# Hybrid transformer layer: branched attention, gated recurrence, convolutional gated feed-forward

A Trainium2 kernel in Tile, and a series of changes to it. Each change is traced through the code, then its result is given.

The kernel normalises 512 tokens, modulates them, and keeps them transposed in eight `hT` tiles, each value split into a high and a low `F32R` part so that `mm3` sums three products. Weights arrive through `loads` in a fixed order: `issue` starts one load ahead into two `raw` slots, and `next_parts` or `take` hands out pieces. Large tensors share 32 `gran` slots of one tag, and every matmul result takes one of eight single-bank `psum` slots. `emit` interleaves Python generators by their fraction of steps done, which fixes the order of the code; Tile tracks each tile's readers and writers and places the semaphores. After attention and the gated recurrence, the output projections, a second modulation, a short convolution and the feed-forward finish the layer.

## The inputs

The reference program's inputs, by name, type and shape:

~~~text
x: float32 [1, 512, 1024]
c: float32 [1, 1024]
positions: int32 [1, 512]
w_ada: float32 [1, 1024, 6144]
b_ada: float32 [1, 6144]
norm1_g: float32 [1, 1024]
w_in: float32 [1, 1024, 3352]
lb_logits: float32 [2, 512]
hg_norm_g: float32 [1, 128]
q_norm_g: float32 [1, 64]
k_norm_g: float32 [1, 3, 64]
pe_cmp: float32 [1, 2, 32, 64]
w_cmp1: float32 [1, 2, 2048, 256]
w_cmp2: float32 [1, 2, 256, 64]
w_out: float32 [1, 1024, 1024]
norm2_g: float32 [1, 1024]
w_up: float32 [1, 1024, 5632]
conv_w: float32 [1, 3, 5632]
conv_b: float32 [1, 5632]
w_down: float32 [1, 2816, 1024]
~~~

## The kernel

This version passes the check below. Parts that the changes do not touch are left out, as marked.

~~~python
from contextlib import ExitStack
import numpy as np
import concourse.bass as bass
import concourse.tile as tile
from concourse import mybir
from concourse._compat import with_exitstack
F32 = mybir.dt.float32
F32R = mybir.dt.float32r
BF16 = mybir.dt.bfloat16
I32 = mybir.dt.int32
AF = mybir.ActivationFunctionType
ALU = mybir.AluOpType
AX = mybir.AxisListType
PSUM = bass.MemoryType.PSUM
P = 128
T = 512
NT = T // P
D = 1024
KT = D // P
FF = 2816
NFF = FF // P
EPS = 1e-6
NEG = -1e30
HD = 64
NCMP = 31
LEVELS = (1, 2, 4, 8, 16, 32, 64)
C_IDENT = 0
C_LMASK = 128
C_CMASK = C_LMASK + 64 * len(LEVELS)
C_CAUS = C_CMASK + NT * 32
C_BLK = C_CAUS + P
C_INV = C_BLK + 4
C_ANY = C_INV + 8
C_COLS = C_ANY + NT
ROPE_INV = [1.0, 0.1939227432012558, 0.03760603070259094, 0.007292664609849453,
# ... lines 36 to 56 left out
def hybrid_layer_kernel(ctx: ExitStack, tc: tile.TileContext, d: dict, out: bass.AP, dbg=None):
    nc = tc.nc
    ve, sc, gp, pe, sp = nc.vector, nc.scalar, nc.gpsimd, nc.tensor, nc.sync
    cst = ctx.enter_context(tc.tile_pool(name="cst", bufs=1))
    gran = ctx.enter_context(tc.tile_pool(name="gran", bufs=32))
    wp = ctx.enter_context(tc.tile_pool(name="wp", bufs=2))
    tp = ctx.enter_context(tc.tile_pool(name="tp", bufs=2))
    sm = ctx.enter_context(tc.tile_pool(name="sm", bufs=4))
    psum = ctx.enter_context(tc.tile_pool(name="psum", bufs=8, space=PSUM))
    ctx.enter_context(tc.manual_schedule())
    uid = [0]
    def nm(s):
        uid[0] += 1
        return f"{s}_{uid[0]}"
    def G(shape, dt=F32, s="g"):
        return gran.tile([P] + list(shape), dt, tag="g", name=nm(s))
    def PS(s="ps"):
        return psum.tile([P, 512], F32, tag="b", name=nm(s))
    def TMP(shape, dt=F32, tag="tmp"):
        n = 1
        for a in shape[1:]:
            n *= a
        if n > 256:
            return tp.tile(shape, dt, tag="t2", name=nm(tag), bufs=8)
        return tp.tile(shape, dt, tag="t1", name=nm(tag), bufs=4)
    def SM(shape, tag, dt=F32):
        return sm.tile(shape, dt, tag=tag, name=nm(tag))
    def f32(ap):
        return ap.bitcast(F32)
    def split(hi, lo, src, eng=None):
        sc.copy(hi, src)
        (eng or ve).tensor_tensor(lo, src, f32(hi), ALU.subtract)
    def mm3(o, ah, al, bh, bl, start, stop):
        pe.matmul(o, ah, bh, start=start, stop=False, skip_group_check=True)
        pe.matmul(o, ah, bl, start=False, stop=False, skip_group_check=True)
        pe.matmul(o, al, bh, start=False, stop=stop, skip_group_check=True)
    def dump(name, ap):
        if dbg is not None:
            o = nc.dram_tensor("dbg_" + name, ap.shape, F32, kind="ExternalOutput").ap()
            sp.dma_start(o, f32(ap))
            dbg.append(name)
    def emit(*streams):
        st = [[0, max(n, 1), g] for g, n in streams]
        while st:
            e = min(st, key=lambda e: e[0] / e[1])
            e[0] += 1
            try:
                next(e[2])
            except StopIteration:
                st.remove(e)
    def chain(*gens):
        for g in gens:
            yield from g
    x_view = d["x"].rearrange("b (i p) c -> p (b i) c", p=P)
    ada_view = d["w_ada"].rearrange("b (k p) c -> p (b k) c", p=P)
    win_view = d["w_in"].rearrange("b (k p) c -> p (b k) c", p=P)
    wo_view = d["w_out"].rearrange("b (k p) c -> p (b k) c", p=P)
    wu_view = d["w_up"].rearrange("b (k p) c -> p (b k) c", p=P)
    wd_view = d["w_down"].rearrange("b (k p) c -> p (b k) c", p=P)
    w1_view = d["w_cmp1"].rearrange("b v (m p) c -> p (b v) m c", p=P)
    out_view = out.rearrange("b (i p) c -> p (b i) c", p=P)
    def load(name, shape, *pieces):
        return name, shape, pieces
    def cols256(name, view, col, k0=0, nk=KT):
        return load(name, [nk, 256], (slice(None), view[:, k0:k0 + nk, col:col + 256]))
    loads = [load("q0", [4, 512], (slice(None), win_view[:, 0:4, 2048:2560])),
             load("q4", [4, 512], (slice(None), win_view[:, 4:8, 2048:2560])),
             cols256("ks", win_view, 2816), cols256("kw", win_view, 3072)]
    loads.append(cols256("hq0", win_view, 0))
    for k0 in (0, 4):
        loads.append(load(f"a{k0}", [4, 280], ((slice(None), slice(None), slice(0, 256)),
                                               win_view[:, k0:k0 + 4, 2560:2816]),
                          ((slice(None), slice(None), slice(256, 280)), win_view[:, k0:k0 + 4, 3328:3352])))
    loads += [cols256("hf1", win_view, 768), cols256("hq1", win_view, 256)]
    loads += [load(f"w1{m}", [2, 4, 256], *[((slice(None), b), w1_view[:, b, 4 * m:4 * m + 4, :])
                                            for b in range(2)]) for m in range(4)]
    loads += [cols256(f"hv{p}", win_view, 1024 + 256 * p) for p in range(2)]
    loads += [cols256(f"hg{p}", win_view, 1536 + 256 * p) for p in range(2)]
    loads += [cols256(f"on{q}", wo_view, 256 * q, 4, 4) for q in range(4)]
    loads += [load(f"oh{r}", [2, D], (slice(None), wo_view[:, 2 * r:2 * r + 2])) for r in range(2)]
    for f in range(NFF):
        loads.append(load(f"up{f}", [2, KT, P], *[((slice(None), s), wu_view[:, :, s * FF + f * P:s * FF + (f + 1) * P])
                                                  for s in range(2)]))
    for half in range(2):
        for k0 in range(0, NFF, 4):
            nk = min(4, NFF - k0)
            loads.append(load(f"dn{half}_{k0}", [nk, 512],
                              (slice(None), wd_view[:, k0:k0 + nk, half * 512:half * 512 + 512])))
    issued = []
    def issue():
        if len(issued) < len(loads):
            name, shape, pieces = loads[len(issued)]
            raw = wp.tile([P] + shape, F32, tag="raw", name=nm("raw"))
            for sl, src in pieces:
                sp.dma_start(raw[sl], src)
            issued.append(raw)
    taken = [0]
    def take(name):
        i = taken[0]
        assert loads[i][0] == name, (loads[i][0], name)
        while len(issued) < min(i + 2, len(loads)):
            issue()
        taken[0] += 1
        return issued[i]
    def parts(raw, eng=None):
        hi = wp.tile(list(raw.shape), F32R, tag="whi", name=nm("whi"))
        lo = wp.tile(list(raw.shape), F32R, tag="wlo", name=nm("wlo"))
        split(hi, lo, raw, eng)
        return hi, lo
# ... lines 166 to 181 left out
    ahead_raw = []
    def next_parts(more=True):
        if not ahead:
            piece()
        w = ahead.pop(0)
        if more:
            piece()
        return w
    crow = cst.tile([8, P], F32, name="crow")
    sp.dma_start(crow, d["c"].rearrange("b (k p) -> (b k) p", p=P))
    cb = cst.tile([P, C_COLS], F32, name="cb")
    sc.dma_start(cb, d["consts"])
    ident = cb[:, C_IDENT:C_IDENT + P]
    vrow = cst.tile([72, P], F32, name="vrow")
# ... lines 196 to 199 left out
    ada = []
    def load_ada():
        k = len(ada)
        r = []
        for s in range(2):
            t = G([KT, P], s="ada")
            sp.dma_start(t, ada_view[:, :, s * D + k * P:s * D + (k + 1) * P])
            r.append(t)
        ada.append(r)
    load_ada()
    xs = []
    for i in range(NT):
        xi = G([D], s="x")
        sp.dma_start(xi, x_view[:, i, :])
        xs.append(xi)
    raw_f = []
    def load_f():
        r = len(raw_f)
        t = G([4, 256], s="rawf")
        sp.dma_start(t, win_view[:, 4 * r:4 * r + 4, 512:768])
        raw_f.append(t)
    issue()
    load_f()
    load_ada()
    load_ada()
    load_f()
    load_ada()
    posi = cst.tile([P, NT], I32, name="posi")
    sp.dma_start(posi, d["positions"].rearrange("b (i p) -> p (b i)", p=P))
    gains = cst.tile([P, 4, HD], F32, name="gains")
    sp.dma_start(gains[:, 0], d["q_norm_g"][0].partition_broadcast(P))
    sp.dma_start(gains[:, 1:4], d["k_norm_g"][0].partition_broadcast(P))
    ones = cst.tile([P, P], F32, name="ones")
    ve.memset(ones, 1.0)
    mhalf = cst.tile([P, 16], F32, name="mhalf")
# ... lines 235 to 237 left out
    csig = cst.tile([P, 8], F32, name="csig")
    sc.activation(csig, vps[:, 0:8], AF.Tanh, scale=0.5)
    cs = cst.tile([P, 8], F32, name="cs")
    ve.scalar_tensor_tensor(cs, csig, 1.0, vps[:, 0:8], ALU.add, ALU.mult)
    ve.tensor_scalar(cs, cs, 0.5, None, ALU.mult)
    pe.transpose(vps[:, 8:80], vrow, ident[0:72, 0:72])
    vt = cst.tile([P, 72], F32, name="vt")
    ve.tensor_copy(vt, vps[:, 8:80])
    bsc1 = cst.tile([P, 8], F32, name="bsc1")
    ve.tensor_scalar(bsc1, vt[:, 8:16], 1.0, None, ALU.add)
    ss1 = cst.tile([P, NT], F32, name="ss1")
    rs1 = cst.tile([P, NT], F32, name="rs1")
    def rstd(o, s, scale, eps):
        n = s.shape[-1]
        ve.tensor_scalar(o, s, scale, eps, ALU.mult, ALU.add)
        gp.tensor_tensor(o, o, mhalf[:, 0:n], ALU.pow)
    xnT = [G([2, T], s="xnT") for _ in range(4)]
    def xn_flip(i):
        for half in range(2):
            ps = PS()
            for k in range(4):
                kk = half * 4 + k
                pe.transpose(ps[:, k * P:(k + 1) * P], xs[i][:, kk * P:(kk + 1) * P], ident)
            for e in range(2):
                src = ps[:, e * 256:e * 256 + 256].rearrange("p (k t) -> p k t", k=2)
                ve.tensor_copy(xnT[2 * half + e][:, :, i * P:(i + 1) * P], src)
    a1 = cst.tile([P, 8], F32, name="a1")
    sh1 = cst.tile([P, 8], F32, name="sh1")
    hT = []
    def ada_dve(k):
# ... lines 268 to 275 left out
        if k:
            gp.tensor_tensor(raw, raw, cs.unsqueeze(2).to_broadcast([P, KT, P]), ALU.mult)
            for w in (4, 2):
                gp.tensor_tensor(raw[:, 0:w], raw[:, 0:w], raw[:, w:2 * w], ALU.add)
    def ada_pe(k, adc):
        raw = ada[k][0]
        if k == 0:
            for j in range(KT):
                pe.matmul(adc[:, 0:1], raw[:, j], cs[:, j:j + 1], start=(j == 0), stop=(j == KT - 1))
        else:
            for j in range(2):
                pe.matmul(adc[:, 0:1], raw[:, j], ones[:, 0:1], start=(j == 0), stop=(j == 1))
        raw = ada[k][1]
        for j in (6, 7):
            pe.matmul(adc[:, 1:2], raw[:, j], cs[:, j:j + 1], start=(j == 6), stop=False)
        for j in range(2):
            pe.matmul(adc[:, 1:2], raw[:, j], ones[:, 0:1], start=False, stop=(j == 1))
    def h_tile(k, adc):
        ve.tensor_tensor(sh1[:, k:k + 1], adc[:, 0:1], vt[:, k:k + 1], ALU.add)
        ve.scalar_tensor_tensor(a1[:, k:k + 1], adc[:, 1:2], bsc1[:, k:k + 1], vt[:, 48 + k:49 + k],
                                ALU.add, ALU.mult)
        h = G([2, T], F32R, s="hT")
        xk = xnT[k // 2][:, k % 2]
        sc.activation(xk, xk, AF.Identity, bias=sh1[:, k:k + 1], scale=a1[:, k:k + 1])
        split(h[:, 0], h[:, 1], xk)
        hT.append(h)
    def first_weights(k):
        if k % 4 == 0:
            rq[0] = take(f"q{k}") if k else issued[0]
            if k == 0:
                taken[0] = 1
        w = G([2, 512], F32R, s="wq")
        split(w[:, 0], w[:, 1], rq[0][:, k % 4])
        if k % 2 == 0:
            wf[0] = G([2, 2, 256], F32R, s="wf")
            split(wf[0][:, 0], wf[0][:, 1], raw_f[k // 4][:, k % 4:k % 4 + 2])
        return w, wf[0]
# ... lines 313 to 315 left out
    accf = [PS("accf") for _ in range(2)]
    adcs = [PS("adc")]
    ada_dve(0)
    ada_pe(0, adcs[0])
    for i in range(NT):
        sq = TMP([P, D], BF16, tag="sq")
        sc.activation(sq, xs[i], AF.Square, accum_out=ss1[:, i:i + 1])
        rstd(rs1[:, i:i + 1], ss1[:, i:i + 1], 1.0 / D, EPS)
        if i:
            ve.tensor_scalar(xs[i - 1], xs[i - 1], rs1[:, i - 1:i], None, ALU.mult)
            if i > 1:
                xn_flip(i - 2)
    xn_flip(2)
    ve.tensor_scalar(xs[3], xs[3], rs1[:, 3:4], None, ALU.mult)
    xn_flip(3)
    h_tile(0, adcs[0])
    w, wfk = first_weights(0)
    for k in range(KT):
        h = hT[k]
        if k + 1 < KT:
            ada_dve(k + 1)
            while len(ada) < min(k + 5, KT):
                load_ada()
            if k == 1:
                issue()
            wn = first_weights(k + 1)
        for i in range(NT):
            sl = slice(i * P, (i + 1) * P)
            mm3(accq[i], h[:, 0, sl], h[:, 1, sl], w[:, 0], w[:, 1], k == 0, k == KT - 1)
            if i == 1 and k + 1 < KT:
                adc = adcs[0][:, 2 * k + 2:2 * k + 4]
                ada_pe(k + 1, adc)
                h_tile(k + 1, adc)
        for j in range(2):
            sl = slice(j * P, (j + 1) * P)
            mm3(accf[j], wfk[:, 0, k % 2, sl], wfk[:, 1, k % 2, sl], h[:, 0], h[:, 1], k == 0, k == KT - 1)
        if k + 1 < KT:
            w, wfk = wn
    identr = cst.tile([P, P], F32R, name="identr")
    identb = cst.tile([P, P], BF16, name="identb")
    causb = cst.tile([P, P], BF16, name="causb")
    gp.tensor_copy(identb, ident)
    gp.tensor_copy(causb, cb[:, C_CAUS:C_CAUS + P])
    sc.copy(identr, ident)
    bsc2 = cst.tile([P, 8], F32, name="bsc2")
    ve.tensor_scalar(bsc2, vt[:, 32:40], 1.0, None, ALU.add)
    lbv = cst.tile([P, 4], F32, name="lbv")
    ve.tensor_tensor(lbv, vt[:, 64:68], vt[:, 68:72], ALU.subtract)
    sc.activation(lbv, lbv, AF.Tanh, scale=0.5)
    fc1 = cst.tile([P, 4], F32, name="fc1")
    ve.tensor_scalar(fc1, lbv, 0.25, 0.75, ALU.mult, ALU.add)
    fc2 = cst.tile([P, 4], F32, name="fc2")
    ve.tensor_scalar(fc2, lbv, -0.25, 0.25, ALU.mult, ALU.add)
    fc2n = cst.tile([P, 4], F32, name="fc2n")
    ve.tensor_scalar(fc2n, fc2, -1.0, None, ALU.mult)
    def proj_tok(res, more=True):
        a = [PS("pt") for _ in range(2)]
        for r in range(2):
            hi, lo = next_parts(more or r == 0)
            for i in range(NT):
                sl = slice(i * P, (i + 1) * P)
                o = a[i // 2][:, i % 2 * 256:i % 2 * 256 + 256]
                for kk in range(4):
                    k = 4 * r + kk
                    mm3(o, hT[k][:, 0, sl], hT[k][:, 1, sl], hi[:, kk], lo[:, kk],
                        k == 0 and i % 2 == 0, k == KT - 1)
                if r == 1 and i % 2:
                    res(i // 2, a[i // 2])
                yield
    def proj_T(res, more=True):
        for j in range(2):
            a = PS("pT")
            hi, lo = next_parts(more or j == 0)
            for k in range(KT):
                mm3(a, hi[:, k], lo[:, k], hT[k][:, 0], hT[k][:, 1], k == 0, k == KT - 1)
                if k % 2 == 1:
                    if k == KT - 1:
                        res(j, a)
                    yield
    sn = cst.tile([P, NT, 8], F32, name="sn")
    co = cst.tile([P, NT, 8], F32, name="co")
    ctab = G([NT, 4, HD], s="ctab")
    stab = cst.tile([P, NT, 4, 16], F32, name="stab")
    hgg = cst.tile([P, P], F32, name="hgg")
    sp.dma_start(hgg, d["hg_norm_g"][0].partition_broadcast(P))
    def rope_tables():
# ... lines 402 to 404 left out
        posf = cst.tile([P, NT], F32, name="posf")
        ve.tensor_copy(posf, posi)
        ang = cst.tile([P, NT, 8], F32, name="ang")
        ve.tensor_tensor(ang, posf.unsqueeze(2).to_broadcast([P, NT, 8]),
                         cb[:, C_INV:C_INV + 8].unsqueeze(1).to_broadcast([P, NT, 8]), ALU.mult)
        rnd = cst.tile([P, NT, 8], F32, name="rnd")
        MAGIC = 12582912.0
# ... lines 412 to 442 left out
    def prep(u):
# ... lines 444 to 479 left out
        pend[:] = [cur, n1, n2]
    def preps(*units):
        for u in units:
            prep(u)
            yield
    HG = [[None] * 3 for _ in range(2)]
    def hg_forget(pr, j, a):
        h = 2 * pr + j
        if j == 0:
            HG[pr][0] = G([2, T], s="hgT")
            HG[pr][1] = G([2, T], s="hgK")
        th = TMP([P, T])
        sc.activation(th, a, AF.Tanh, scale=0.5)
        ve.tensor_scalar(HG[pr][0][:, j], th, fc2[:, h:h + 1], fc1[:, h:h + 1], ALU.mult, ALU.add)
        ve.tensor_scalar(HG[pr][1][:, j], th, fc2n[:, h:h + 1], fc2[:, h:h + 1], ALU.mult, ALU.add)
    def hg_query(pr, j, a):
        if j == 0:
            HG[pr][2] = G([2, T], s="hgQ")
        th = TMP([P, T])
        sc.activation(th, a, AF.Tanh, scale=0.5)
        ve.scalar_tensor_tensor(HG[pr][2][:, j], th, 1.0, a, ALU.add, ALU.mult)
    for j in range(2):
        hg_forget(0, j, accf[j])
    QS = []
    def q_unit(i):
        def split_q(n):
            qr = n[2][:, 0, :, 0]
            qhl = G([8, 2, HD], F32R, s="qhl")
            split(qhl[:, :, 0, :], qhl[:, :, 1, :], qr)
            n.append(qhl)
        def flip_q(n):
            qs = G([8, P], F32R, s="qs")
            for half in range(2):
                ps = PS()
                for h in range(4):
                    pe.matmul(ps[:, h * P:(h + 1) * P], n[3][:, half * 4 + h].rearrange("p a e -> p (a e)"),
                              identr, start=True, stop=True)
                sc.copy(qs[:, half * 4:half * 4 + 4], ps.rearrange("p (h t) -> p h t", h=4))
            QS.append(qs)
        return accq[i].rearrange("p (a h e) -> p a h e", a=1, e=HD), i, 0, 1, split_q, flip_q
    KK = {}
    VV = G([NT, 2, 2, HD], s="VV")
    kva = {}
    def kv_unit(b, hb):
        a = kva[b, hb].rearrange("p (i kv g e) -> p i kv g e", i=2, kv=2, g=2)
        def copy_v(n):
            sc.copy(VV[:, 2 * hb:2 * hb + 2, b], a[:, :, 1])
            if hb == 0:
                for g in range(2):
                    KK[b, g] = G([2, T], F32R, s="KK")
        def flip_k(n):
            kd = n[2]
            ps = PS()
            for g in range(2):
                for t in range(2):
                    pe.transpose(ps[:, (2 * g + t) * P:(2 * g + t + 1) * P],
                                 kd[:, t, g].rearrange("p a e -> p (a e)"), ident)
            for g in range(2):
                sl = slice(hb * 256, hb * 256 + 256)
                split(KK[b, g][:, 0, sl], KK[b, g][:, 1, sl], ps[:, g * 256:g * 256 + 256])
        return a[:, :, 0], 2 * hb, 2 + b, 2, copy_v, flip_k
    gates = cst.tile([P, NT, 24], F32, name="gates")
    kv2 = G([2, 2, 256], s="kv2")
    acca = []
    def proj_a():
        acca.extend(PS("acca") for _ in range(NT))
        for a in range(0, KT, 2):
            hi, lo = next_parts()
            for b in range(2):
                k = a + b
                for i in range(NT):
                    sl = slice(i * P, (i + 1) * P)
                    mm3(acca[i][:, 0:280], hT[k][:, 0, sl], hT[k][:, 1, sl], hi[:, b], lo[:, b],
                        k == 0, k == KT - 1)
                yield
    def a_unit(i):
        def copy_vg(n):
            th = SM([P, 24], "gth")
            sc.activation(th, acca[i][:, 256:280], AF.Tanh, scale=0.5)
            ve.tensor_scalar(gates[:, i], th, 0.5, 0.5, ALU.mult, ALU.add)
            vd = TMP([P, 2, 2, HD], tag="vd")
            sc.copy(vd, acca[i][:, P:2 * P].rearrange("p (g e) -> p g e", e=HD).unsqueeze(2)
                    .to_broadcast([P, 2, 2, HD]))
            n.append(vd)
        def flip_kv(n):
            ps = PS()
            for b in range(2):
                for g in range(2):
                    q = b * 2 + g
                    src = n[3][:, g] if b else n[2][:, 0, g]
                    pe.transpose(ps[:, q * P:(q + 1) * P], src.rearrange("p a e -> p (a e)"), ident)
            pv = ps.rearrange("p (q u two) -> p q u two", q=4, two=2)
            kv = kv2.rearrange("p b g u -> p (b g) u")
            ve.tensor_copy(kv[0:64, :, i * 64:(i + 1) * 64], pv[0:64, :, :, 0])
            sc.copy(kv[64:128, :, i * 64:(i + 1) * 64], pv[64:128, :, :, 1])
        return acca[i][:, 0:P].rearrange("p (a g e) -> p a g e", a=1, e=HD), i, 1, 2, copy_vg, flip_kv
    def put(dct, key):
        def f(hb, a):
            dct[key, hb] = a
        return f
    w2_view = d["w_cmp2"].rearrange("b v (k p) e -> p (b v) k e", p=P)
    wpe = G([4, P, 2], s="wpe").rearrange("p a b c -> p (a b c)")
    perow = wpe[0:32, 0:P]
    w2 = wpe[:, P:P + 384].rearrange("p (k r e) -> p k r e", k=2, r=3)
    sp.dma_start(perow, d["pe_cmp"].rearrange("b v (m r) e -> (b v m) (r e)", r=2))
    for r in range(2):
        sp.dma_start(w2[:, :, r], w2_view[:, 0])
    sp.dma_start(w2[:, :, 2], w2_view[:, 1])
    pet = cst.tile([P, 32], F32, name="pet")
    KC = cst.tile([P, 2, 64], F32R, name="KC")
    BD = cst.tile([P, 2, 4, HD], F32, name="BD")
    FL = []
    cps = []
    def cmp_flat():
        ps = PS()
        pe.transpose(ps[:, 0:32], perow, ident[0:32, 0:32])
        ve.tensor_copy(pet, ps[:, 0:32])
        for b in range(2):
            f = G([16, 2, 32], s="flat")
            gp.memset(f[:, :, :, 31:32], 0.0)
            for g in range(2):
                for m2 in range(2):
                    src = kv2[:, b, g, 8 * m2:8 * m2 + 248].rearrange("p (n m) -> p m n", m=8)
                    (gp if g else ve).tensor_tensor(f[:, 8 * m2:8 * m2 + 8, g, 0:31], src,
                                                    pet[:, b * 16 + 8 * m2:b * 16 + 8 * m2 + 8].unsqueeze(2)
                                                    .to_broadcast([P, 8, 31]), ALU.add)
            FL.append(f)
        cps.append(PS("cps"))
    def cmp_hidden(mq):
        w1 = take(f"w1{mq}")
        for m in range(4):
            for b in range(2):
                mm = 4 * mq + m
                pe.matmul(cps[0][64 * b:64 * b + 64, 0:256], FL[b][:, mm].rearrange("p g n -> p (g n)"),
                          w1[:, b, m], start=(mm == 0), stop=(mm == 15))
            yield
    def cmp_out():
        cth = TMP([P, 256], tag="cth")
        sc.activation(cth, cps[0][:, 0:256], AF.Tanh, scale=0.5)
        chs = TMP([P, 256], tag="chs")
        ve.scalar_tensor_tensor(chs, cth, 1.0, cps[0][:, 0:256], ALU.add, ALU.mult)
        yield
        ps = PS()
        for k in range(2):
            pe.transpose(ps[:, k * P:(k + 1) * P], chs[:, k * P:(k + 1) * P], ident)
        chT = TMP([P, 2, 64], tag="chT")
        chV = TMP([P, 2, 2, 4, 32], tag="chV")
        pv = ps[:, 0:256].rearrange("p (k b g n) -> p k b g n", k=2, b=2, g=2)
        ve.tensor_scalar(chT.rearrange("p k (g n) -> p k g n", g=2), pv[:, :, 0], 0.5, None, ALU.mult)
        for k in range(2):
            for g in range(2):
                ve.tensor_scalar(chV[:, k, g], pv[:, k, 1, g].unsqueeze(1).to_broadcast([P, 4, 32]), 0.5,
                                 None, ALU.mult)
        yield
        ps = PS()
        for k in range(2):
            pe.matmul(ps[:, 0:64], w2[:, k, 0:2].rearrange("p a e -> p (a e)"), chT[:, k], start=(k == 0),
                      stop=(k == 1))
        for g in range(2):
            o = ps[:, 64 + g * HD:64 + (g + 1) * HD]
            for k in range(2):
                pe.matmul(o, chV[:, k, g].rearrange("p r n -> p (r n)"), w2[:, k, 2],
                          start=(k == 0), stop=(k == 1))
        split(KC[:, 0], KC[:, 1], ps[:, 0:64])
        for g in range(2):
            ve.tensor_tensor(BD[:, g], ps[:, 64 + g * HD:64 + (g + 1) * HD].unsqueeze(1).to_broadcast([P, 4, HD]),
                             cb[:, C_BLK:C_BLK + 4].unsqueeze(2).to_broadcast([P, 4, HD]), ALU.mult)
        yield
    mixN = [None] * NT
    oTs = {}
    def attn_units():
        us = []
        for i in range(NT):
            for h in range(8):
                us += [(i, h, (0, 1))] if i < 2 else [(i, h, (0,)), (i, h, (1,))]
            us.append((i, None, None))
        return us
    def cmp_scores(i):
        ps = PS("S")
        for h in range(8):
            for e in range(2):
                g = h // 4
                pe.matmul(ps[:, h * 32:h * 32 + 32], QS[i][:, h], KC[:, e, g * 32:g * 32 + 32],
                          start=(e == 0), stop=(e == 1))
        s3 = TMP([P, 8, 32], tag="sc3")
        ve.tensor_tensor(s3, ps[:, 0:256].rearrange("p (h n) -> p h n", h=8),
                         cb[:, C_CMASK + 32 * i:C_CMASK + 32 * i + 32].unsqueeze(1)
                         .to_broadcast([P, 8, 32]), ALU.add)
        mx = SM([P, 8], "cmx")
        ve.tensor_reduce(mx, s3, AX.X, ALU.max)
        ve.tensor_tensor(s3, s3, mx.unsqueeze(2).to_broadcast([P, 8, 32]), ALU.subtract)
        sc.activation(s3, s3, AF.Exp)
        return s3
    def cmp_norm(i, s3):
        su = SM([P, 8], "csu")
        ve.tensor_reduce(su, s3, AX.X, ALU.add)
        ve.reciprocal(su, su)
        gv = gates[:, i].rearrange("p (h b) -> p h b", b=3)
        ve.scalar_tensor_tensor(su, su, cb[:, C_ANY + i:C_ANY + i + 1], gv[:, :, 0], ALU.mult, ALU.mult)
        ve.tensor_tensor(s3, s3, su.unsqueeze(2).to_broadcast([P, 8, 32]), ALU.mult)
    def scores(u):
        i, h, bs = u
        if h is None:
            return cmp_scores(i)
        g, W, n = h // 4, (i + 1) * P, len(bs)
        ps = PS("S")
        for e, b in enumerate(bs):
            o = ps[:, e * W:(e + 1) * W]
            pe.matmul(o, QS[i][:, h], KK[b, g][:, 0, 0:W], start=True, stop=False)
            pe.matmul(o, QS[i][:, h], KK[b, g][:, 1, 0:W], start=False, stop=False)
            pe.matmul(o[:, W - P:W], identb, causb, start=False, stop=True)
        mx = SM([P, 2], "mx")
        ve.tensor_reduce(mx[:, 0:n], ps[:, 0:n * W].rearrange("p (b w) -> p b w", b=n), AX.X, ALU.max,
                         negate=True)
        pt = TMP([P, 512], tag="pt")
        su = SM([P, 2], "su")
        for e in range(n):
            sl = slice(e * W, (e + 1) * W)
            sc.activation(pt[:, sl], ps[:, sl], AF.Exp, bias=mx[:, e:e + 1], accum_out=su[:, e:e + 1])
        return pt, su
    def weigh(u, st):
        i, h, bs = u
        if h is None:
            cmp_norm(i, st)
            return st
        pt, su = st
        W, n = (i + 1) * P, len(bs)
        gv = gates[:, i].rearrange("p (h b) -> p h b", b=3)
        ve.reciprocal(su[:, 0:n], su[:, 0:n])
        for e, b in enumerate(bs):
            sl = slice(e * W, (e + 1) * W)
            ve.tensor_scalar(pt[:, sl], pt[:, sl], su[:, e:e + 1], gv[:, h, 1 + b:2 + b], ALU.mult, ALU.mult)
        return pt
    def flip(u, pt):
        i, h, bs = u
        ps = PS("F")
        n = 2 if h is None else len(bs) * (i + 1)
        src = pt.rearrange("p h n -> p (h n)") if h is None else pt
        for j in range(n):
            pe.transpose(ps[:, j * P:(j + 1) * P], src[:, j * P:(j + 1) * P], ident)
        pT = TMP([P, n * P], tag="pT")
        sc.copy(pT, ps[:, 0:n * P])
        return pT
    def values(u, pT):
        i, h, bs = u
        if h is None:
            for pr in range(4):
# ... lines 727 to 737 left out
        for e, b in enumerate(bs):
            for j in range(i + 1):
                q = e * (i + 1) + j
                pe.matmul(oTs[i][r:r + 64, h // 2], VV[:, j, b, g], pT[:, q * P:(q + 1) * P],
                          start=(h < 2 and b == 0 and j == 0), stop=False, skip_group_check=True)
    def attention():
        us = attn_units()
        n = len(us)
        st = {}
        for s in range(n + 3):
            if s < n:
                st[s] = scores(us[s])
            if 0 <= s - 1 < n:
                st[s - 1] = weigh(us[s - 1], st[s - 1])
            yield
            if 0 <= s - 2 < n:
                st[s - 2] = flip(us[s - 2], st[s - 2])
            yield
            if 0 <= s - 3:
                values(us[s - 3], st.pop(s - 3))
    A1 = [None]
    def hg_levels(pr, res):
        TT, KS, QP = HG[pr]
        AD = G([2, NT, P], s="hgA")
# ... lines 762 to 772 left out
        L = 1
# ... lines 774 to 828 left out
    HV = [None] * 2
    HGT = [None] * 2
    def hg_value_out(pr):
        def f(hb, a):
            if hb == 0:
                HV[pr] = G([NT, 256], s="hv")
            sc.copy(HV[pr][:, 2 * hb:2 * hb + 2], a.rearrange("p (i c) -> p i c", i=2))
        return f
    def hg_gate_out(pr):
        def f(hb, a):
            if hb == 0:
                HGT[pr] = G([NT, 256], s="hgt")
            th = TMP([P, T])
            sc.activation(th, a, AF.Tanh, scale=0.5)
            ve.scalar_tensor_tensor(th, th, 1.0, a, ALU.add, ALU.mult)
            gp.tensor_tensor(HGT[pr][:, 2 * hb:2 * hb + 2].rearrange("p i (h e) -> p (i h) e", h=2),
                             th.rearrange("p (h e) -> p h e", h=4),
                             hgg.unsqueeze(1).to_broadcast([P, 4, P]), ALU.mult)
        return f
# ... lines 848 to 877 left out
    def hg_flip(i):
        on = ons.pop(i)
        ps = PS()
        for h in range(4):
            pe.transpose(ps[:, h * P:(h + 1) * P], on[:, h], ident)
        m = G([2, 4, P], F32R, s="mixH")
        split(m[:, 0], m[:, 1], ps.rearrange("p (h t) -> p h t", h=4))
        mixH[i] = m
    ada_last = []
    def ada_half(s, q, row):
        acc = wp.tile([P, 512], F32, tag="adacc", name=nm("adacc"), bufs=2)
# ... lines 889 to 892 left out
        for r in range(4):
            raw = wp.tile([P, 2, 512], F32, tag="araw", name=nm("araw"), bufs=1)
# ... lines 895 to 905 left out
    def ada_rows(s, res):
        for q in range(2):
            acc = yield from ada_half(s, q, True)
            def last(acc=acc, q=q):
                ps = PS()
                pe.matmul(ps, ones, acc, start=True, stop=True)
                sc.copy(res[:, q * 512:(q + 1) * 512], ps)
            ada_last.append(last)
    def ada_cols(s, dst, bias, gain=None):
        for q in range(2):
            acc = yield from ada_half(s, q, False)
            def last(acc=acc, q=q):
                ps = PS()
                for k in range(4):
                    pe.matmul(ps[:, k:k + 1], acc[:, k * P:(k + 1) * P], ones[:, 0:1], start=True, stop=True)
                sl = slice(4 * q, 4 * q + 4)
                ve.tensor_tensor(dst[:, sl], ps[:, 0:4], bias[:, sl], ALU.add)
                if gain is not None:
                    ve.tensor_tensor(dst[:, sl], dst[:, sl], gain[:, sl], ALU.mult)
            ada_last.append(last)
    a2 = cst.tile([P, 8], F32, name="a2")
    sh2 = cst.tile([P, 8], F32, name="sh2")
    gt1 = G([D], s="gt1")
    adas = chain(ada_cols(3, sh2, vt[:, 24:32]), ada_cols(4, a2, bsc2, vt[:, 56:64]), ada_rows(2, gt1))
    def part(g, n):
        for _ in range(n):
            if next(g, g) is g:
                return
            yield
    emit((proj_tok(put(kva, 0)), 8), (preps(*[q_unit(i) for i in range(NT)]), 4))
    emit((proj_tok(put(kva, 1)), 8), (preps(kv_unit(0, 0), kv_unit(0, 1), None), 4), (part(adas, 4), 4))
    emit((proj_T(lambda j, a: hg_query(0, j, a)), 8), (preps(kv_unit(1, 0), kv_unit(1, 1), None), 4), (part(adas, 4), 4))
    emit((proj_a(), 8), (preps(None, None), 3), (part(adas, 4), 4))
    emit((proj_T(lambda j, a: hg_forget(1, j, a)), 8), (preps(*[a_unit(i) for i in range(NT)]), 4), (part(adas, 3), 3))
    emit((proj_T(lambda j, a: hg_query(1, j, a), more=False), 8), (preps(None, None, None), 4), (part(adas, 3), 3))
    cmp_flat()
    attn = attention()
    lev0 = hg_levels(0, As[0])
    lev1 = hg_levels(1, As[1])
    dense = chain(proj_tok(hg_value_out(0)), proj_tok(hg_value_out(1)), proj_tok(hg_gate_out(0)),
                  proj_tok(hg_gate_out(1)))
    emit((part(attn, 14), 14), (chain(*[cmp_hidden(m) for m in range(4)], cmp_out()), 20), (part(lev0, 8), 8),
         (part(adas, 2), 2))
    emit((attn, 96), (dense, 33), (lev0, 33), (lev1, 41), (adas, 32))
    while ada_last:
        ada_last.pop(0)()
    x1 = []
    accn = {}
    def out_nsa(q):
        hi, lo = next_parts(q < 3)
        cols = slice(256 * q, 256 * q + 256)
        xin = wp.tile([P, NT, 256], F32, tag="xin", name=nm("xin"), bufs=1)
        sp.dma_start(xin, x_view[:, :, cols])
        for b in range(2):
            a = PS("on")
            for t in range(2):
                m = mixN[2 * b + t]
                for k in range(4):
                    mm3(a[:, t * 256:t * 256 + 256], m[:, 0, k], m[:, 1, k], hi[:, k], lo[:, k],
                        k == 0, k == 3)
            tt = TMP([P, 2, 256])
            ve.tensor_tensor(tt, a.rearrange("p (i c) -> p i c", i=2),
                             gt1[:, cols].unsqueeze(1).to_broadcast([P, 2, 256]), ALU.mult)
# ... lines 969 to 973 left out
    def out_weights(r):
        raw = take(f"oh{r}")
        for e in range(2):
            hi = G([2, 512], F32R, s="woh")
            lo = G([2, 512], F32R, s="wol")
            split(hi, lo, raw[:, e].rearrange("p (c n) -> p c n", n=512))
            wo.append((hi, lo))
    h2T = []
    ss2 = cst.tile([P, NT], F32, name="ss2")
    rs2 = cst.tile([P, NT], F32, name="rs2")
    hxs = {}
    def out_hg(i):
# ... lines 986 to 988 left out
        for half in range(2):
            cols = slice(half * 512, half * 512 + 512)
            a = PS("oh")
            for k in range(4):
                mm3(a, m[:, 0, k], m[:, 1, k], wo[k][0][:, half], wo[k][1][:, half], k == 0, k == 3)
            tt = TMP([P, T])
            ve.tensor_tensor(tt, a, gt1[:, cols], ALU.mult)
            ve.tensor_tensor(x1[i][:, cols], x1[i][:, cols], tt, ALU.add)
        sq = TMP([P, D], BF16, tag="sq")
        sc.activation(sq, x1[i], AF.Square, accum_out=ss2[:, i:i + 1])
        rstd(rs2[:, i:i + 1], ss2[:, i:i + 1], 1.0 / D, EPS)
        hx = G([D], s="hx")
        ve.tensor_scalar(hx, x1[i], rs2[:, i:i + 1], None, ALU.mult)
        hxs[i] = hx
        dump(f"x1{i}", x1[i])
    def h2_flip(i):
        hx = hxs.pop(i)
        if not h2T:
            h2T.extend((G([2, T], F32R, s="h2h"), G([2, T], F32R, s="h2l")) for _ in range(KT // 2))
        sl = slice(i * P, (i + 1) * P)
        for half in range(2):
            ps = PS()
            for k in range(4):
                kk = half * 4 + k
                pe.transpose(ps[:, k * P:(k + 1) * P], hx[:, kk * P:(kk + 1) * P], ident)
            t = TMP([P, 4, P], tag="h2t")
            for k in range(4):
                kk = half * 4 + k
                sc.activation(t[:, k], ps[:, k * P:(k + 1) * P], AF.Identity, bias=sh2[:, kk:kk + 1],
                              scale=a2[:, kk:kk + 1])
            for e in range(2):
                hi, lo = h2T[2 * half + e]
                split(hi[:, :, sl], lo[:, :, sl], t[:, 2 * e:2 * e + 2])
    cv = cst.tile([P, 176], F32, name="cv")
    def conv_weights():
        cw = d["conv_w"].rearrange("b j (k p) -> (b j k) p", p=P)
        cbv = d["conv_b"].rearrange("b (k p) -> (b k) p", p=P)
        for r in range(2):
            crw = TMP([88, P], tag="crow")
            if r == 0:
                sp.dma_start(crw, cw[0:88])
            else:
                sp.dma_start(crw[0:44], cw[88:132])
                sp.dma_start(crw[44:88], cbv)
            ps = PS()
            pe.transpose(ps[:, 0:88], crw, ident[0:88, 0:88])
            ve.tensor_copy(cv[:, r * 88:(r + 1) * 88], ps[:, 0:88])
# ... lines 1036 to 1049 left out
    gT = []
    us = {}
    ys = {}
    wts = {}
    def up_mm(st, sl, n=1):
        if st not in us:
            us[st] = PS("u")
            if st > 1:
                wts[st] = next_parts()
        hi, lo = wts[st]
        for k in range(KT):
            mm3(us[st][:, sl], hi[:, k], lo[:, k], h2T[k // 2][0][:, k % 2, sl], h2T[k // 2][1][:, k % 2, sl], k == 0,
                k == KT - 1)
    def up_post(st):
        f, s = divmod(st, 2)
        u = us.pop(st)
        c = s * NFF + f
        y = TMP([P, T], tag="y")
        sc.activation(y, u, AF.Identity, bias=cv[:, 132 + c:133 + c], scale=cv[:, 88 + c:89 + c])
        ve.scalar_tensor_tensor(y[:, 1:], u[:, :T - 1], cv[:, 44 + c:45 + c], y[:, 1:], ALU.mult, ALU.add)
        ve.scalar_tensor_tensor(y[:, 2:], u[:, :T - 2], cv[:, c:c + 1], y[:, 2:], ALU.mult, ALU.add)
        ys[s] = y
        if s == 0:
            sc.activation(y, y, AF.Silu)
        else:
            gp.tensor_tensor(ys[0], ys[0], y, ALU.mult)
            if f < NFF - 1:
                g = G([2, T], F32R, s="gT") if f < NFF - 2 else wp.tile([P, 2, T], F32R, tag="araw", name="g20", bufs=1)
                g = (g[:, 0], g[:, 1])
            else:
                g = (TMP([P, T], F32R, tag="ghi"), TMP([P, T], F32R, tag="glo"))
            split(g[0], g[1], ys[0])
            gT.append(g)
    gt2 = wp.tile([P, D], F32, tag="xin", name="gt2", bufs=1)
# ... lines 1084 to 1134 left out
_INS = ["x", "c", "positions", "w_ada", "b_ada", "norm1_g", "w_in", "lb_logits", "hg_norm_g", "q_norm_g",
        "k_norm_g", "pe_cmp", "w_cmp1", "w_cmp2", "w_out", "norm2_g", "w_up", "conv_w", "conv_b", "w_down"]
def kernel(**inputs):
# ... lines 1138 to 1141 left out
    for name in _INS + ["consts"]:
        a = shape_constants() if name == "consts" else np.ascontiguousarray(inputs[name])
        arrays[f"in_{name}"] = a
        d[name] = nc.dram_tensor(f"in_{name}", a.shape, mybir.dt.from_np(a.dtype), kind="ExternalInput").ap()
    out = nc.dram_tensor("out_x", (1, T, D), F32, kind="ExternalOutput").ap()
# ... lines 1147 to 1151 left out
~~~

## The check

Each version is built for the chip and then run in the instruction-level simulator with its race detector on. The run must end, and the outputs must be finite and agree with the reference within bounds. A version can fail by a data race (a PSUM bank conflict among them), a semaphore race, a deadlock, NaN or inf, wrong values, a read of memory that it has not written, or a refusal by the build. The simulator fills memory that was never written with NaN and refuses most reads of bytes that still belong to an earlier tile. Tile gives a tile its slot at its first write; tiles of one tag take their slots in the order in which the code first writes them, while other ready work may be reordered; a deadlock over slots is found when the kernel is built.

## Change 1, to the kernel above

~~~diff
--- before.py
+++ after.py
@@ -326,10 +326,10 @@
             if i > 1:
                 xn_flip(i - 2)
     xn_flip(2)
+    w, wfk = first_weights(0)
     ve.tensor_scalar(xs[3], xs[3], rs1[:, 3:4], None, ALU.mult)
     xn_flip(3)
     h_tile(0, adcs[0])
-    w, wfk = first_weights(0)
     for k in range(KT):
         h = hT[k]
         if k + 1 < KT:
@@ -524,9 +524,10 @@
         a = kva[b, hb].rearrange("p (i kv g e) -> p i kv g e", i=2, kv=2, g=2)
         def copy_v(n):
             sc.copy(VV[:, 2 * hb:2 * hb + 2, b], a[:, :, 1])
-            if hb == 0:
+            if not KK:
                 for g in range(2):
-                    KK[b, g] = G([2, T], F32R, s="KK")
+                    for e in range(2):
+                        KK[g, e] = G([NT, 2, P], F32R, s="KK")
         def flip_k(n):
             kd = n[2]
             ps = PS()
@@ -534,9 +535,10 @@
                 for t in range(2):
                     pe.transpose(ps[:, (2 * g + t) * P:(2 * g + t + 1) * P],
                                  kd[:, t, g].rearrange("p a e -> p (a e)"), ident)
+            sl = slice(2 * hb, 2 * hb + 2)
             for g in range(2):
-                sl = slice(hb * 256, hb * 256 + 256)
-                split(KK[b, g][:, 0, sl], KK[b, g][:, 1, sl], ps[:, g * 256:g * 256 + 256])
+                split(KK[g, 0][:, sl, b], KK[g, 1][:, sl, b],
+                      ps[:, g * 256:g * 256 + 256].rearrange("p (t n) -> p t n", t=2))
         return a[:, :, 0], 2 * hb, 2 + b, 2, copy_v, flip_k
     gates = cst.tile([P, NT, 24], F32, name="gates")
     kv2 = G([2, 2, 256], s="kv2")
@@ -586,7 +588,7 @@
         sp.dma_start(w2[:, :, r], w2_view[:, 0])
     sp.dma_start(w2[:, :, 2], w2_view[:, 1])
     pet = cst.tile([P, 32], F32, name="pet")
-    KC = cst.tile([P, 2, 64], F32R, name="KC")
+    KC = cst.tile([P, 2, 2, 32], F32R, name="KC")
     BD = cst.tile([P, 2, 4, HD], F32, name="BD")
     FL = []
     cps = []
@@ -640,7 +642,7 @@
             for k in range(2):
                 pe.matmul(o, chV[:, k, g].rearrange("p r n -> p (r n)"), w2[:, k, 2],
                           start=(k == 0), stop=(k == 1))
-        split(KC[:, 0], KC[:, 1], ps[:, 0:64])
+        split(KC[:, :, 0], KC[:, :, 1], ps[:, 0:64].rearrange("p (g n) -> p g n", g=2))
         for g in range(2):
             ve.tensor_tensor(BD[:, g], ps[:, 64 + g * HD:64 + (g + 1) * HD].unsqueeze(1).to_broadcast([P, 4, HD]),
                              cb[:, C_BLK:C_BLK + 4].unsqueeze(2).to_broadcast([P, 4, HD]), ALU.mult)
@@ -657,14 +659,14 @@
     def cmp_scores(i):
         ps = PS("S")
         for h in range(8):
-            for e in range(2):
-                g = h // 4
-                pe.matmul(ps[:, h * 32:h * 32 + 32], QS[i][:, h], KC[:, e, g * 32:g * 32 + 32],
-                          start=(e == 0), stop=(e == 1))
+            g = h // 4
+            pe.matmul(ps[:, h * 64:h * 64 + 64], QS[i][:, h], KC[:, g], start=True, stop=True)
+        pv = ps.rearrange("p (h e n) -> p h e n", h=8, e=2)
         s3 = TMP([P, 8, 32], tag="sc3")
-        ve.tensor_tensor(s3, ps[:, 0:256].rearrange("p (h n) -> p h n", h=8),
+        ve.tensor_tensor(s3, pv[:, :, 0],
                          cb[:, C_CMASK + 32 * i:C_CMASK + 32 * i + 32].unsqueeze(1)
                          .to_broadcast([P, 8, 32]), ALU.add)
+        ve.tensor_tensor(s3, pv[:, :, 1], s3, ALU.add)
         mx = SM([P, 8], "cmx")
         ve.tensor_reduce(mx, s3, AX.X, ALU.max)
         ve.tensor_tensor(s3, s3, mx.unsqueeze(2).to_broadcast([P, 8, 32]), ALU.subtract)
@@ -683,11 +685,11 @@
             return cmp_scores(i)
         g, W, n = h // 4, (i + 1) * P, len(bs)
         ps = PS("S")
-        for e, b in enumerate(bs):
-            o = ps[:, e * W:(e + 1) * W]
-            pe.matmul(o, QS[i][:, h], KK[b, g][:, 0, 0:W], start=True, stop=False)
-            pe.matmul(o, QS[i][:, h], KK[b, g][:, 1, 0:W], start=False, stop=False)
-            pe.matmul(o[:, W - P:W], identb, causb, start=False, stop=True)
+        o = ps[:, 0:n * W].rearrange("p (b j t) -> p j b t", b=n, t=P)
+        bsl = slice(bs[0], bs[0] + n)
+        pe.matmul(o, QS[i][:, h], KK[g, 0][:, 0:i + 1, bsl], start=True, stop=False)
+        pe.matmul(o, QS[i][:, h], KK[g, 1][:, 0:i + 1, bsl], start=False, stop=False)
+        pe.matmul(o[:, i], identb, causb.unsqueeze(1).to_broadcast([P, n, P]), start=False, stop=True)
         mx = SM([P, 2], "mx")
         ve.tensor_reduce(mx[:, 0:n], ps[:, 0:n * W].rearrange("p (b w) -> p b w", b=n), AX.X, ALU.max,
                          negate=True)
@@ -706,9 +708,13 @@
         W, n = (i + 1) * P, len(bs)
         gv = gates[:, i].rearrange("p (h b) -> p h b", b=3)
         ve.reciprocal(su[:, 0:n], su[:, 0:n])
+        ve.tensor_tensor(su[:, 0:n], su[:, 0:n], gv[:, h, 1 + bs[0]:1 + bs[0] + n], ALU.mult)
         for e, b in enumerate(bs):
             sl = slice(e * W, (e + 1) * W)
-            ve.tensor_scalar(pt[:, sl], pt[:, sl], su[:, e:e + 1], gv[:, h, 1 + b:2 + b], ALU.mult, ALU.mult)
+            if b:
+                sc.activation(pt[:, sl], pt[:, sl], AF.Copy, scale=su[:, e:e + 1])
+            else:
+                ve.tensor_scalar(pt[:, sl], pt[:, sl], su[:, e:e + 1], None, ALU.mult)
         return pt
     def flip(u, pt):
         i, h, bs = u
~~~

The change moves `first_weights(0)` earlier, lays out `KK` and `KC` by group, merges score matmuls across branches and halves, and folds gates into `su`. Two things are to be checked: whether the merged matmuls in `scores` and `cmp_scores` pair each output column with the intended group, branch and half, and whether the `gran` slots suffice in first-write order with all four `KK` tiles allocated together.

`KK[g, e]` is laid out as block, branch, position. `flip_k` writes blocks `2 * hb` and `2 * hb + 1` of branch `b`, high part to e = 0, low part to e = 1. The operand `KK[g, 0][:, 0:i + 1, bsl]` runs j, b, t, and the view `"p (b j t) -> p j b t"` runs alike, so column b·W + j·128 + t receives its own key. n·W is at most 512, one bank, and only the first matmul has `start=True`. `o[:, i]` is the last block of each branch. `KC[:, g]` is 32 high then 32 low columns; eight heads fill 512, and two additions join the halves. The Trainium skill's PSUM page says a first matmul clears bits, not data, so earlier heads survive.

At the early `first_weights(0)`, 8 `ada`, 4 `xs`, 4 `xnT` and 2 `rawf` tiles precede `wq` and `wf`: 20 of 32. When `flip_k` first writes four `KK` tiles, the tiles named beside them are 8 `hT`, `hgT`, `hgK`, `ctab`, `wpe`, `VV`, 4 `qs` and at most 4 `qhl`: 25 in all.

Verdict: it passes the check.

Result: the version passed the check.

## Change 2, on top of change 1

This one passes the check and is taken as given; a later change starts from it.

~~~diff
--- before.py
+++ after.py
@@ -122,14 +122,14 @@
     loads = [load("q0", [4, 512], (slice(None), win_view[:, 0:4, 2048:2560])),
              load("q4", [4, 512], (slice(None), win_view[:, 4:8, 2048:2560])),
              cols256("ks", win_view, 2816), cols256("kw", win_view, 3072)]
-    loads.append(cols256("hq0", win_view, 0))
     for k0 in (0, 4):
         loads.append(load(f"a{k0}", [4, 280], ((slice(None), slice(None), slice(0, 256)),
                                                win_view[:, k0:k0 + 4, 2560:2816]),
                           ((slice(None), slice(None), slice(256, 280)), win_view[:, k0:k0 + 4, 3328:3352])))
-    loads += [cols256("hf1", win_view, 768), cols256("hq1", win_view, 256)]
+    loads += [cols256("hq0", win_view, 0), cols256("hf1", win_view, 768)]
     loads += [load(f"w1{m}", [2, 4, 256], *[((slice(None), b), w1_view[:, b, 4 * m:4 * m + 4, :])
                                             for b in range(2)]) for m in range(4)]
+    loads += [cols256("hq1", win_view, 256)]
     loads += [cols256(f"hv{p}", win_view, 1024 + 256 * p) for p in range(2)]
     loads += [cols256(f"hg{p}", win_view, 1536 + 256 * p) for p in range(2)]
     loads += [cols256(f"on{q}", wo_view, 256 * q, 4, 4) for q in range(4)]
@@ -326,10 +326,10 @@
             if i > 1:
                 xn_flip(i - 2)
     xn_flip(2)
-    w, wfk = first_weights(0)
     ve.tensor_scalar(xs[3], xs[3], rs1[:, 3:4], None, ALU.mult)
     xn_flip(3)
     h_tile(0, adcs[0])
+    w, wfk = first_weights(0)
     for k in range(KT):
         h = hT[k]
         if k + 1 < KT:
@@ -654,7 +654,8 @@
         for i in range(NT):
             for h in range(8):
                 us += [(i, h, (0, 1))] if i < 2 else [(i, h, (0,)), (i, h, (1,))]
-            us.append((i, None, None))
+            if i:
+                us += [(j, None, None) for j in ((0, 1) if i == 1 else (i,))]
         return us
     def cmp_scores(i):
         ps = PS("S")
@@ -939,20 +940,19 @@
                 return
             yield
     emit((proj_tok(put(kva, 0)), 8), (preps(*[q_unit(i) for i in range(NT)]), 4))
-    emit((proj_tok(put(kva, 1)), 8), (preps(kv_unit(0, 0), kv_unit(0, 1), None), 4), (part(adas, 4), 4))
-    emit((proj_T(lambda j, a: hg_query(0, j, a)), 8), (preps(kv_unit(1, 0), kv_unit(1, 1), None), 4), (part(adas, 4), 4))
-    emit((proj_a(), 8), (preps(None, None), 3), (part(adas, 4), 4))
-    emit((proj_T(lambda j, a: hg_forget(1, j, a)), 8), (preps(*[a_unit(i) for i in range(NT)]), 4), (part(adas, 3), 3))
-    emit((proj_T(lambda j, a: hg_query(1, j, a), more=False), 8), (preps(None, None, None), 4), (part(adas, 3), 3))
-    cmp_flat()
+    emit((proj_tok(put(kva, 1)), 8), (preps(kv_unit(0, 0), kv_unit(0, 1), None), 3), (part(adas, 4), 4))
+    emit((proj_a(), 8), (preps(kv_unit(1, 0), kv_unit(1, 1), None, None), 4), (part(adas, 4), 4))
     attn = attention()
     lev0 = hg_levels(0, As[0])
     lev1 = hg_levels(1, As[1])
     dense = chain(proj_tok(hg_value_out(0)), proj_tok(hg_value_out(1)), proj_tok(hg_gate_out(0)),
                   proj_tok(hg_gate_out(1)))
-    emit((part(attn, 14), 14), (chain(*[cmp_hidden(m) for m in range(4)], cmp_out()), 20), (part(lev0, 8), 8),
-         (part(adas, 2), 2))
-    emit((attn, 96), (dense, 33), (lev0, 33), (lev1, 41), (adas, 32))
+    emit((proj_T(lambda j, a: hg_query(0, j, a)), 8), (preps(*[a_unit(i) for i in range(NT)]), 4), (part(adas, 4), 4))
+    emit((proj_T(lambda j, a: hg_forget(1, j, a), more=False), 8), (preps(None, None, None), 6), (part(attn, 10), 10), (part(adas, 3), 3))
+    cmp_flat()
+    emit((chain(*[cmp_hidden(m) for m in range(4)], cmp_out()), 20), (part(attn, 16), 16), (part(lev0, 8), 8), (part(adas, 3), 3))
+    emit((proj_T(lambda j, a: hg_query(1, j, a)), 8), (part(attn, 12), 12), (part(lev0, 8), 8), (part(adas, 3), 3))
+    emit((attn, 72), (dense, 33), (lev0, 25), (lev1, 41), (adas, 32))
     while ada_last:
         ada_last.pop(0)()
     x1 = []
@@ -1010,21 +1010,21 @@
     def h2_flip(i):
         hx = hxs.pop(i)
         if not h2T:
-            h2T.extend((G([2, T], F32R, s="h2h"), G([2, T], F32R, s="h2l")) for _ in range(KT // 2))
+            h2T.extend(G([2, T], F32R, s="h2T") for _ in range(KT))
         sl = slice(i * P, (i + 1) * P)
         for half in range(2):
             ps = PS()
             for k in range(4):
                 kk = half * 4 + k
                 pe.transpose(ps[:, k * P:(k + 1) * P], hx[:, kk * P:(kk + 1) * P], ident)
-            t = TMP([P, 4, P], tag="h2t")
             for k in range(4):
                 kk = half * 4 + k
-                sc.activation(t[:, k], ps[:, k * P:(k + 1) * P], AF.Identity, bias=sh2[:, kk:kk + 1],
+                pk = ps[:, k * P:(k + 1) * P]
+                t = TMP([P, P], tag="h2t")
+                ve.tensor_scalar(t, pk, a2[:, kk:kk + 1], sh2[:, kk:kk + 1], ALU.mult, ALU.add)
+                sc.activation(h2T[kk][:, 0, sl], pk, AF.Identity, bias=sh2[:, kk:kk + 1],
                               scale=a2[:, kk:kk + 1])
-            for e in range(2):
-                hi, lo = h2T[2 * half + e]
-                split(hi[:, :, sl], lo[:, :, sl], t[:, 2 * e:2 * e + 2])
+                ve.tensor_tensor(h2T[kk][:, 1, sl], t, f32(h2T[kk][:, 0, sl]), ALU.subtract)
     cv = cst.tile([P, 176], F32, name="cv")
     def conv_weights():
         cw = d["conv_w"].rearrange("b j (k p) -> (b j k) p", p=P)
@@ -1064,8 +1064,7 @@
                 wts[st] = next_parts()
         hi, lo = wts[st]
         for k in range(KT):
-            mm3(us[st][:, sl], hi[:, k], lo[:, k], h2T[k // 2][0][:, k % 2, sl], h2T[k // 2][1][:, k % 2, sl], k == 0,
-                k == KT - 1)
+            mm3(us[st][:, sl], hi[:, k], lo[:, k], h2T[k][:, 0, sl], h2T[k][:, 1, sl], k == 0, k == KT - 1)
     def up_post(st):
         f, s = divmod(st, 2)
         u = us.pop(st)
~~~

## Change 3, on top of change 1

~~~diff
--- before.py
+++ after.py
@@ -326,10 +326,10 @@
             if i > 1:
                 xn_flip(i - 2)
     xn_flip(2)
-    w, wfk = first_weights(0)
     ve.tensor_scalar(xs[3], xs[3], rs1[:, 3:4], None, ALU.mult)
     xn_flip(3)
     h_tile(0, adcs[0])
+    w, wfk = first_weights(0)
     for k in range(KT):
         h = hT[k]
         if k + 1 < KT:
@@ -588,7 +588,7 @@
         sp.dma_start(w2[:, :, r], w2_view[:, 0])
     sp.dma_start(w2[:, :, 2], w2_view[:, 1])
     pet = cst.tile([P, 32], F32, name="pet")
-    KC = cst.tile([P, 2, 2, 32], F32R, name="KC")
+    KC = cst.tile([P, 2, 64], F32R, name="KC")
     BD = cst.tile([P, 2, 4, HD], F32, name="BD")
     FL = []
     cps = []
@@ -642,7 +642,7 @@
             for k in range(2):
                 pe.matmul(o, chV[:, k, g].rearrange("p r n -> p (r n)"), w2[:, k, 2],
                           start=(k == 0), stop=(k == 1))
-        split(KC[:, :, 0], KC[:, :, 1], ps[:, 0:64].rearrange("p (g n) -> p g n", g=2))
+        split(KC[:, 0], KC[:, 1], ps[:, 0:64])
         for g in range(2):
             ve.tensor_tensor(BD[:, g], ps[:, 64 + g * HD:64 + (g + 1) * HD].unsqueeze(1).to_broadcast([P, 4, HD]),
                              cb[:, C_BLK:C_BLK + 4].unsqueeze(2).to_broadcast([P, 4, HD]), ALU.mult)
~~~

The change moves `first_weights(0)` back after `h_tile(0, adcs[0])` and restores the `[P, 2, 64]` shape of `KC` with its matching `split` in `cmp_out`. Two things are to be checked: whether the first writes of the `hT`, `wq` and `wf` tiles find `gran` slots in the new order, and whether `KC[:, g]` in `cmp_scores` selects the high and low halves of group `g`.

Before `first_weights(0)` the `gran` tiles first written are 8 `ada`, 4 `xs`, 4 `xnT` and 2 `rawf`. `h_tile(0, adcs[0])` now adds `hT[0]`, then `wq` and `wf` follow: 21 of 32. `first_weights(0)` reads only `issued[0]` and `raw_f[0]`, so its place after `h_tile` leaves its inputs alone. The slots suffice.

`KC` is now `[P, 2, 64]`, and `split(KC[:, 0], KC[:, 1], ps[:, 0:64])` makes dimension 1 the part: index 0 holds the high parts of both groups, index 1 the low parts of both. `cmp_scores` still passes `KC[:, g]` with `g = h // 4`, where dimension 1 was the group. Both shapes give 64 columns, so the build accepts the matmul.

For heads 0 to 3 the 64 columns are group 0 high, then group 1 high. The two additions of `pv[:, :, 0]` and `pv[:, :, 1]` sum scores against two different groups' keys. For heads 4 to 7 both halves are low remainders, so the real scores vanish. The softmax over compressed keys, and the output, come out wrong.

Verdict: it gives wrong values.

Result: the version gave wrong values.

~~~text
output 0 (1, 512, 1024): relative error 9.328e-02 (under 2e-2 is asked for); farthest at (0, 295, 781): -203.11553955078125 for 51.5960693359375
~~~

## Change 4, on top of change 2

~~~diff
--- before.py
+++ after.py
@@ -1010,21 +1010,21 @@
     def h2_flip(i):
         hx = hxs.pop(i)
         if not h2T:
-            h2T.extend(G([2, T], F32R, s="h2T") for _ in range(KT))
+            h2T.extend((G([2, T], F32R, s="h2h"), G([2, T], F32R, s="h2l")) for _ in range(KT // 2))
         sl = slice(i * P, (i + 1) * P)
         for half in range(2):
             ps = PS()
             for k in range(4):
                 kk = half * 4 + k
                 pe.transpose(ps[:, k * P:(k + 1) * P], hx[:, kk * P:(kk + 1) * P], ident)
+            t = TMP([P, 4, P], tag="h2t")
             for k in range(4):
                 kk = half * 4 + k
-                pk = ps[:, k * P:(k + 1) * P]
-                t = TMP([P, P], tag="h2t")
-                ve.tensor_scalar(t, pk, a2[:, kk:kk + 1], sh2[:, kk:kk + 1], ALU.mult, ALU.add)
-                sc.activation(h2T[kk][:, 0, sl], pk, AF.Identity, bias=sh2[:, kk:kk + 1],
+                sc.activation(t[:, k], ps[:, k * P:(k + 1) * P], AF.Identity, bias=sh2[:, kk:kk + 1],
                               scale=a2[:, kk:kk + 1])
-                ve.tensor_tensor(h2T[kk][:, 1, sl], t, f32(h2T[kk][:, 0, sl]), ALU.subtract)
+            for e in range(2):
+                hi, lo = h2T[2 * half + e]
+                split(hi[:, :, sl], lo[:, :, sl], t[:, 2 * e:2 * e + 2])
     cv = cst.tile([P, 176], F32, name="cv")
     def conv_weights():
         cw = d["conv_w"].rearrange("b j (k p) -> (b j k) p", p=P)
@@ -1064,7 +1064,8 @@
                 wts[st] = next_parts()
         hi, lo = wts[st]
         for k in range(KT):
-            mm3(us[st][:, sl], hi[:, k], lo[:, k], h2T[k][:, 0, sl], h2T[k][:, 1, sl], k == 0, k == KT - 1)
+            mm3(us[st][:, sl], hi[:, k], lo[:, k], h2T[k // 2][0][:, k % 2, sl], h2T[k // 2][1][:, k % 2, sl], k == 0,
+                k == KT - 1)
     def up_post(st):
         f, s = divmod(st, 2)
         u = us.pop(st)
~~~

The change stores `h2T` as four pairs of high and low tiles, and has `h2_flip` fill one four-block temporary `t` and split it two blocks at a time. Two things are to be checked: whether `h2_flip` and `up_mm` agree on which tile and index hold each k, and whether the larger `t` fits the `t2` slots among that tag's other users.

`h2T` holds four pairs of `[2, T]` tiles. In `h2_flip` the activation for k writes `t[:, k]` with the bias and scale of `kk = half * 4 + k`. The split for `e` sends `t[:, 2 * e:2 * e + 2]` to pair `2 * half + e`, so kk lands in pair kk // 2 at inner index kk % 2. `up_mm` reads `h2T[k // 2][0][:, k % 2, sl]` for the high part and `h2T[k // 2][1][:, k % 2, sl]` for the low part. All eight k agree, and the tiles number eight of 4 KiB in either storage.

`t` has 4 × 128 = 512 elements, so `TMP` puts it under `t2`, with eight slots. Its 2 KiB equals `sq`, which is 1024 elements of two bytes, so the slot size stands. Four activations write `t` and two `split` calls read it inside the same pass over `half`; no later line names it. Of the other users, the `tt` and `sq` of `out_hg` are finished within it, and `up_post` keeps at most `ys[0]`, `ys[1]` and the last `ghi` and `glo`: four slots. Among these users a slot for `t` comes free.

Verdict: it passes the check.

Result: the version passed the check.
